# A change to a kernel

A Trainium2 kernel in raw Bass. Each change is traced through the code before it is run; then its result is given, and at the end why.

## The inputs

From the reference program:

~~~python
D_MODEL = 1024
BATCH = 1
SEQ = 128
DEPTH = 2
DEC_BATCH = 1
DEC_SEQ = 512
PAST_LEN = 128
GRID_W = 64
N_MIXERS = 2
N_CONV_LAYERS = (DEPTH + 1) // 2
N_SSD_LAYERS = DEPTH // 2
CONV_K = 31
SSM_INNER = 2 * D_MODEL
SSM_HEAD_DIM = 64
SSM_HEADS = SSM_INNER // SSM_HEAD_DIM
SSM_GROUPS = 4
HEADS_PER_GROUP = SSM_HEADS // SSM_GROUPS
D_STATE = 128
SSM_CONV_K = 5
SSM_CONV_DIM = SSM_INNER + 2 * SSM_GROUPS * D_STATE
SSM_IN_DIM = SSM_INNER + SSM_CONV_DIM + 2 * SSM_HEADS
SSD_CHUNK = 128
N_EXPERTS = 16
EXPERT_FF = D_MODEL
EC_CAPACITY_FACTOR = 2
ALPHA = (2 * DEPTH) ** 0.25
BETA = (8 * DEPTH) ** -0.25
LN_EPS = 1e-5
kernel_name = "hybrid_conv_ssd_ecmoe_diffusion_step"
~~~

The reference program's inputs, by name, type and shape:

~~~text
x_prompt: float32 [1, 128, 1024]
x_sample: float32 [1, 512, 1024]
state_ssd: float32 [1, 1, 2, 32, 64, 128]
c: float32 [1, 1024]
c_ctx: float32 [1024]
ada_w: float32 [2, 1024, 6144]
ada_b: float32 [2, 6144]
ln_mix_g: float32 [2, 1024]
ln_mix_b: float32 [2, 1024]
ln_ffn_g: float32 [2, 1024]
ln_ffn_b: float32 [2, 1024]
conv_pw1_w: float32 [1, 1024, 2048]
conv_pw1_b: float32 [1, 2048]
conv_dw_w: float32 [1, 31, 1024]
conv_dw_b: float32 [1, 1024]
conv_ln_g: float32 [1, 1024]
conv_ln_b: float32 [1, 1024]
conv_pw2_w: float32 [1, 1024, 1024]
conv_pw2_b: float32 [1, 1024]
ssd_in_w: float32 [1, 1024, 5184]
ssd_conv_w: float32 [1, 5, 3072]
ssd_conv_b: float32 [1, 3072]
ssd_dt_bias: float32 [1, 2, 32]
ssd_a_log: float32 [1, 2, 32]
ssd_d_skip: float32 [1, 32]
ssd_norm_w: float32 [1, 2048]
ssd_out_w: float32 [1, 2048, 1024]
router_w: float32 [2, 1024, 16]
moe_w_gate: float32 [2, 16, 1024, 1024]
moe_w_up: float32 [2, 16, 1024, 1024]
moe_w_down: float32 [2, 16, 1024, 1024]
~~~

## The kernel

This version passes the check below. Parts that the changes do not touch are left out, as marked.

~~~python
from contextlib import ExitStack
import numpy as np
import concourse.bass as bass
from concourse import mybir
F32 = mybir.dt.float32
F32R = mybir.dt.float32r
U32 = mybir.dt.uint32
ALU = mybir.AluOpType
ACT = mybir.ActivationFunctionType
AX = mybir.AxisListType
P = 128
D = 1024
KC = D // P
NS = 4
NT = 5
TOK = NT * P
SAMPLE = NS * P
DEPTH = 2
ALPHA = (2 * DEPTH) ** 0.25
# ... lines 20 to 31 left out
HG = 8
HD = 64
# ... lines 34 to 77 left out
C_ID, C_LE, C_GE, C_ONE, C_GT, C_LT, C_MEAN, C_FOLD = (i * P for i in range(8))
# ... lines 79 to 99 left out
    def sync(self, but=0):
        self.eng.wait_ge(self.sem, self.off + self.n - but)
def build(nc, w_stream, w_moe, x_in, params, consts, router, w_dt, ln_rows, pw2_b, ssd_rows, state_in, y_out, state_out,
          h_rows, z_rows):
    ctx = ExitStack()
    with ctx:
# ... lines 106 to 109 left out
        bank = [ctx.enter_context(nc.psum_tensor(f"bank{i}", [P, 512], F32)) for i in range(8)]
        ring, ring_low = [], []
        for i in range(R):
            slot_at = (nc.sbuf_base + 31) // 32 * 32
            ring.append(sb(f"ring{i}", [P, UNIT]))
            ring_low.append(nc.alloc_sbuf_tensor_at(f"ring_low{i}", [P, UNIT], F32R, offset=slot_at))
        X_at = (nc.sbuf_base + 31) // 32 * 32
        X = sb("X", [P, NT, D])
        hT_h = nc.alloc_sbuf_tensor_at("hT_h", [P, KC, TOK], F32R, offset=X_at)
        hT_at = (nc.sbuf_base + 31) // 32 * 32
        hT = sb("hT", [P, KC, TOK])
        hT_l = nc.alloc_sbuf_tensor_at("hT_l", [P, KC, TOK], F32R, offset=hT_at)
        cst_at = (nc.sbuf_base + 31) // 32 * 32
# ... lines 123 to 134 left out
        tmp = sb("tmp", [P, 2, 512])
# ... lines 136 to 138 left out
        scr = sb("scr", [P, SCR])
# ... lines 140 to 151 left out
        def take_r(name, stage, *shape):
# ... lines 153 to 155 left out
            return nc.alloc_sbuf_tensor_at(name, [P, *shape], F32R, offset=scr_at + 4 * o)
# ... lines 157 to 172 left out
        hid = tmp[:, :, :].rearrange("p a b -> p (a b)")
# ... lines 174 to 187 left out
        top_i = nc.alloc_sbuf_tensor_at("top_i", [P, CAP_S], U32, offset=scr_at + 4 * at["moe"])
        at["moe"] += CAP_S
        slot_i = nc.alloc_sbuf_tensor_at("slot_i", [P, EXPERTS], U32, offset=scr_at + 4 * at["moe"])
# ... lines 191 to 204 left out
        BT = take("ssd", TOK + 8)
        CT = take("ssd", TOK + 8)
        CB = take("ssd", TOK)
# ... lines 208 to 211 left out
        lead = da
# ... lines 213 to 223 left out
        Em = take("ssd", 4, TOK)
        at["ssd"] = mark
        xn = take("ssd", NT, D)
        at["ssd"] = mark
        yT_l = take_r("yT_l", "ssd", NT, 4, P)
        yT_h = take_r("yT_h", "ssd", 4, TOK)
        mark = at["ssd"]
        dtmp = take("ssd", 3, NT * 64)
        at["ssd"] = mark
        wo_h = take_r("wo_h", "ssd", 4, D)
        at["ssd"] = mark
        wz_h = take_r("wz_h", "ssd", KC, 512)
        wx_h = [nc.alloc_sbuf_tensor_at("wx_h0", [P, KC, P], F32R, offset=xw_at),
                nc.alloc_sbuf_tensor_at("wx_h1", [P, KC, P], F32R, offset=tmp_at)]
        o_sb = [ln_gb[:, i, :] for i in range(2)]
        def wo_high(g):
            return wo_h if g < GROUPS - 1 else ring_low[UNITS % R][:, :].rearrange("p (k n) -> p k n", n=D)
# ... lines 241 to 246 stand in the diff
        bar = [nc.alloc_sbuf_tensor_at("bar_f", [P, P], F32R, offset=cst_at + 4 * C_LT),
               nc.alloc_sbuf_tensor_at("bar_b", [P, P], F32R, offset=cst_at + 4 * C_GT)]
        ident = cst[:, C_ID:C_ID + P]
        m_le, m_ge = cst[:, C_LE:C_LE + P], cst[:, C_GE:C_GE + P]
        m_gt, m_lt = cst[:, C_GT:C_GT + P], cst[:, C_LT:C_LT + P]
        ones, mean_w = cst[:, C_ONE:C_ONE + P], cst[:, C_MEAN:C_MEAN + P]
        fold = cst[:, C_FOLD:C_FOLD + 2]
        row_f = cst[:, C_ROW:C_ROW + NT]
        def par_v(name, *shape):
            a, b = COLS[name]
            w = par[:, a:b]
            return w.rearrange("p (a b) -> p a b", b=shape[-1]) if shape else w
        ada_bT = par_v("ada_b")
        pw1_b = par_v("pw1_b")
        dw_w = par_v("dw_w", TAPS)
        dw_b = par_v("dw_b")
        cln_g, cln_b = par_v("cln_g"), par_v("cln_b")
        sc_w, sc_b = par_v("sc_w", STAPS), par_v("sc_b")
        norm_w = par_v("norm_w")
        cond = par_v("cond")
        ln_c = par_v("ln_c")
        landed = [sem(f"slot_landed{i}") for i in range(R)]
        ent_landed = [sem(f"ent_landed{i}") for i in range(NE)]
        gathered = [sem(f"gathered{i}") for i in range(2)]
        x_back = [sem(f"x_back{t}") for t in range(NT)]
        x_half = [sem(f"x_half{h}") for h in range(2)]
        o_added = [sem(f"o_added{i}") for i in range(2)]
        names = """tap_ready z_late route_tr pool_zero rows_loaded sq_zero first_landed xin_act rows_tr wo_high wo_low yT_low half_copied pool_step par_loaded cst_loaded ln_loaded ssdp_loaded state_loaded
            dve_step act_step fold_ready turn_mm turn_a turn_v adab_ready cond_ready ada_mm mrow_ready ada_tr mT_ready
            lgT_ready hT_tr hTs_ready hTp_ready gate_mm gate_ready pw1_done glu_a glu_sig conv_ready mean_mm centered
            sq_ready var_mm var_ready rstd_ready normed v_ready v_high v_low pw_high pw_low f_mm f_added ln_stat ln_normed x_ready
            logits_mm lg_ready exp_ready aff_ready top_ready slots_ready hback_tr hback_ready z_stored rows_stored
# ... lines 279 to 285 stand in the diff
        def y_bank(g, t):
            return bank[4 + t if t < NS else 3 if g == GROUPS - 1 else 4]
        def ada_bank(L, u):
            return bank[4 if L == 0 and u in (2, 3) else 4 + u % 2]
        def gate_part(stage):
            return 16 if stage % 2 == 0 else 40
        def shift_part(stage):
            return 0 if stage % 2 == 0 else 24
        def turn_pair(b, t):
            return {1: ((4, 5), (2, 3), (0, 1)), 3: ((4, 5), (6, 7), (2, 3))}.get(b, ((4, 5), (6, 7), (0, 1)))[t % 3]
        def turn_n(b, t):
            return NT * (b - 1) + t
        def turn_cols(b, k, t):
            if b == 2 * DEPTH:
                o = 2 * KC * (b - 1) + k
                return ln_c[:, o:o + 1], ln_c[:, o + KC:o + KC + 1]
            L, sh, c = b // 2, shift_part(b), int(t == NS)
            return mT[:, L, sh + 8 + k, c:c + 1], mT[:, L, sh + k, c:c + 1]
# ... lines 304 to 313 left out
        def glu(c, eng, step, gated, n_gated):
            step.eng.wait_ge(s["glu_a"], 2 * c + 2)
            step(eng.tensor_tensor(upad[:, c, 0:8, HALO:HALO + GRID_W], upad[:, c, 0:8, HALO:HALO + GRID_W],
                                   sig[:, c, 0:SAMPLE].rearrange("p (r w) -> p r w", w=GRID_W), ALU.mult))
            step(eng.tensor_tensor(upad[:, c, 8, HALO:PITCH], upad[:, c, 8, HALO:PITCH],
                                   sig[:, c, SAMPLE:SAMPLE + PITCH - HALO], ALU.mult))
            step.sync()
            eng.tensor_tensor(upad[:, c, 9, 0:PITCH - HALO], upad[:, c, 9, 0:PITCH - HALO],
                              sig[:, c, SAMPLE + GRID_W - HALO:TOK], ALU.mult).then_inc(gated, 1)
# ... lines 323 to 326 left out
        def _(sp):
# ... lines 328 to 357 left out
            def load_experts(L, before):
                for i in range(ENTRIES):
# ... lines 360 to 362 left out
                    elif i >= NE:
# ... lines 364 to 398 left out
        def _(pe):
# ... lines 400 to 460 left out
            def turn(b, t):
# ... lines 462 to 466 left out
                elif b == 1:
                    pe.wait_ge(s["f_added"], 8 if t < 2 else 10)
                elif b == 3:
# ... lines 470 to 478 left out
                src = xn if b == 2 else X
                for k in range(KC):
                    ins = pe.transpose(turned(b, k, t), src[:, t, k * P:(k + 1) * P], ident)
                    if k % 4 == 3:
                        ins.then_inc(s["turn_mm"], 1)
            def keep_busy(i, n):
                for _ in range(n):
                    pe.matmul(bank[i][:, :].rearrange("p (a b) -> p a b", b=P), ident,
                              ident.rearrange("p (a b) -> p a b", a=1).broadcast_to([P, 4, P]), start=True, stop=True)
# ... lines 488 to 496 left out
            def gates(b, b0=4):
                L, g0 = b // 2, gate_part(b)
                pe.wait_ge(s["mT_ready"], 96 if b == 0 else 48 * (L + 1))
                for c in range(2):
                    for h in range(2):
                        for i in range(4):
                            ins = pe.matmul(bank[b0 + 2 * c + h][:, i * P:(i + 1) * P],
                                            mT[:, L, g0 + 4 * h + i, c:c + 1].broadcast_to([P, P]), ident,
# ... lines 505 to 642 left out
            def moe(L):
# ... lines 644 to 685 left out
                for part, out in ((1, slice(0, CAP_S)), (0, slice(0, CAP_S)), (2, slice(CAP_S, SLOTS))):
                    p = slice(32 * part, 32 * part + EXPERTS)
                    n = out.stop - out.start
                    for c, src in enumerate((top_v[p, 0:n], top_f[p, 0:n])):
                        ins = pe.matmul(bank[(4, 5, 4)[part]][out, c * EXPERTS:(c + 1) * EXPERTS], src, ident[p, p],
# ... lines 691 to 725 left out
            def ssd_project(g, j):
# ... lines 727 to 729 left out
                if g and j < 2:
                    pe.wait_ge(s["exp_m"], 80 * g)
# ... lines 732 to 748 left out
            def turn_wait(g, q):
# ... lines 750 to 753 left out
                elif g:
                    pe.wait_ge(s["yT_low"], 4 * NT * g)
                return n
            def ssd_turn(g, q):
                n = turn_wait(g, q)
                pe.wait_ge(s["xf_ready"], 6 * g + q + 1)
                src = BT if q == 0 else cv[:, q % 2, :]
                for t in range(NT):
                    out = bank[4 + n % 2][:, t * P:(t + 1) * P] if t < NS else bank[6 + n % 2][:, 0:P]
                    ins = pe.transpose(out, src[:, tile_cols(t)], ident)
# ... lines 764 to 784 left out
            def turn_y(g, t):
                pe.wait_ge(s["y_z"], NT * g + t + 1)
                if t == 0:
                    pe.wait_ge(s["off_added"], 8 * (g + 1))
                    pe.wait_ge(s["prev_ready"], 8 * (g + 1))
# ... lines 790 to 817 left out
            def ssd_sums():
                pe.wait_ge(s["da_ready"], 1)
                for c in range(NT):
                    bk = bank[(7, 7, 6, 6, 5)[c]]
                    o = 192 * (c % 2)
                    pe.matmul(bk[:, o:o + 32], m_le, da[:, c, 0:32], start=True, stop=True)
                    pe.matmul(bk[:, o + 32:o + 64], m_ge, da[:, c, 32:64], start=True, stop=True)
                    pe.matmul(bk[:, o + 64:o + 96], m_gt, da[:, c, 0:32], start=True, stop=True)
                    pe.matmul(bk[:, o + 96:o + 128], m_lt, da[:, c, 32:64], start=True, stop=True)
                    pe.matmul(bk[:, o + 128:o + 192], ones, da[:, c, :], start=True, stop=True).then_inc(s["cum_mm"], 1)
                for c in range(NT):
                    bk, o = bank[4 + c // 3], (c % 3) * P + 192 * (c // 3)
                    for j in range(4):
                        dr = j % 2
                        ins = pe.matmul(bk[32 * j:32 * j + 32, o:o + P], da[:, c, 32 * dr:32 * dr + 32],
                                        m_le if dr == 0 else m_ge, start=True, stop=True)
                ins.then_inc(s["cumT_mm"], 1)
# ... lines 835 to 850 stand in the diff
                    if H >= 2:
# ... lines 852 to 858 stand in the diff
                    pe.wait_ge(s["raw_ready"], 6 * g + 6)
                else:
                    ssd_turn(g, 3)
                    pe.wait_ge(s["raw_ready"], 6)
                    pe.wait_ge(s["bar_ready"], 3)
                    seg(0)
                    seg(1)
                    ssd_turn(g, 4)
                    pe.wait_ge(s["xs_a"], 4)
                    pe.wait_ge(s["xs_v"], 4)
                    keep_busy(5, 2)
                    ssd_turn(g, 5)
                pe.wait_ge(s["xs_a"], TURNS * (g + 1))
                pe.wait_ge(s["xs_v"], TURNS * (g + 1))
                if g:
                    pe.wait_ge(s["out_added"], 10 * g - 1)
                for i in range(2 * HG):
                    if g and i == 1:
                        pe.wait_ge(s["out_added"], 10 * g)
                    if g or i >= 2:
                        seg(i)
                    if i >= 2:
                        z_part(g, i - 2)
                    if i >= 4 and i % 2 == 0:
                        ydiag(i // 2 - 2)
                z_part(g, 14)
                ydiag(HG - 2)
                z_part(g, 15)
                ydiag(HG - 1)
                pe.wait_ge(s["exp_m"], 80 * (g + 1))
                for i, (dr, c, off, stt, noff, nst, prev) in enumerate(scan_tasks()):
                    noff += 8 * g
                    nst += 8 * g
                    if off:
                        if noff % 8 < 2:
                            pe.wait_ge(s["yd_added"], HG * (g + 1))
                        else:
                            pe.wait_ge(s["off_added"], noff - 1)
                        pe.wait_ge(s["state_loaded"], 32 * (g + 1))
                        if prev:
                            pe.wait_ge(s["prev_ready"], 8 * g + prev)
                        pe.matmul(bank[4 + noff % 2][:, :], CT[:, tile_cols(c)], prevS[:, dr, :],
                                  start=True, stop=True).then_inc(s["off_mm"], 1)
                    if stt:
                        pe.wait_ge(s["xw_ready"], nst + 1)
                        if nst % 8 < 2:
                            pe.wait_ge(s["z_silu"], NT * g + 1 + nst % 8)
                        else:
                            pe.wait_ge(s["prev_ready"], nst - 1)
                        pe.matmul(bank[6 + nst % 2][:, :], Btok[:, c, :], xw[:, nst % 2, :], start=True, stop=True)\
                          .then_inc(s["st_mm"], 1)
# ... lines 910 to 959 left out
        def _(act):
            step = Steps(act, s["act_step"])
            A = nc.scalar.activation
            def ada_row(L, u):
# ... lines 964 to 966 left out
                A(mrow[:, u % 2, :], ada_bank(L, u)[:, :], ACT.Copy).then_inc(s["mrow_ready"], 1)
            def ada_bias(L, u):
# ... lines 969 to 971 left out
                for i in range(4):
                    c = 4 * ADA_COLS[L][u] + i
                    A(mT[:, L, c, :], ada_bank(L, u)[:, 2 * i:2 * i + 2], ACT.Identity,
                      bias=ada_bT[:, 48 * L + c:48 * L + c + 1]).then_inc(s["mT_ready"], 1)
            def pw1_evac(c):
                for part in range(2):
# ... lines 978 to 982 left out
                    if part == 0:
                        bias = pw1_b[:, c:c + 1]
                        step(A(upad[:, c, 0:8, HALO:HALO + GRID_W], a.rearrange("p (r w) -> p r w", w=GRID_W),
                               ACT.Identity, bias=bias))
                        step(A(upad[:, c, 8, HALO:PITCH], b[:, 0:PITCH - HALO], ACT.Identity, bias=bias))
                        step.sync()
                        A(upad[:, c, 9, 0:PITCH - HALO], b[:, GRID_W - HALO:P], ACT.Identity, bias=bias)\
                            .then_inc(s["glu_a"], 1)
                    else:
                        bias = pw1_b[:, 8 + c:9 + c]
                        step(A(sig[:, c, 0:SAMPLE], a, ACT.Sigmoid, bias=bias))
                        step.sync()
                        A(sig[:, c, SAMPLE:TOK], b, ACT.Sigmoid, bias=bias).then_inc(s["glu_a"], 1)
            def turn_evac(b, t):
# ... lines 997 to 1000 left out
                for k in range(4):
                    scale, bias = turn_cols(b, k, t)
                    A(hT[:, k, t * P:(t + 1) * P], turned(b, k, t), ACT.Identity, bias=bias, scale=scale)\
                        .then_inc(s["turn_a"], 1)
            def first_evac(k):
                act.wait_ge(s["mT_ready"], 8 if k < 4 else 16)
                act.wait_ge(s["hT_tr"], k + 1)
                A(hT[:, k, 0:SAMPLE], bank[(3, 6)[k % 2]][:, :], ACT.Identity, bias=mT[:, 0, k, 0:1],
                  scale=mT[:, 0, 8 + k, 0:1]).then_inc(s["hTs_ready"], 1)
            def gate_evac(b, b0=4):
                for i in range(4):
                    act.wait_ge(s["gate_mm"], 4 * b + i + 1)
                    A(gate_bc[:, i // 2, (i % 2) * 512:(i % 2 + 1) * 512], bank[b0 + i][:, :], ACT.Copy,
                      scale=1.0 if b == 0 else 1.0 / ALPHA).then_inc(s["gate_ready"], 1)
            def normalise(b, t):
# ... lines 1016 to 1019 left out
                step(A(nmean[:, 1, t:t + 1], nmean[:, 0, t:t + 1], ACT.Copy, scale=r))
                step.sync()
                A((xn if b == 1 else X)[:, t, :], X[:, t, :], ACT.Identity, bias=nmean[:, 1, t:t + 1], scale=r)\
# ... lines 1023 to 1053 left out
            def pw2_high(n):
# ... lines 1055 to 1057 left out
                A(pw_h[n // 2][:, 4 * (n % 2):4 * (n % 2) + 4, :], w, ACT.Copy).then_inc(s["pw_high"], 1)
# ... lines 1059 to 1069 left out
            for k in range(KC):
                act.wait_ge(s["normed"], k + 1)
                A(v[:, k, :], v[:, k, :], ACT.Silu, bias=cln_b[:, k:k + 1], scale=cln_g[:, k:k + 1])\
                    .then_inc(s["v_ready"], 1)
                act.wait_ge(s["v_ready"], k + 1)
                A(v_h[:, k, :], v[:, k, :], ACT.Copy).then_inc(s["v_high"], 1)
# ... lines 1076 to 1090 left out
            def gate_rows(b):
                for i in range(4):
# ... lines 1093 to 1095 left out
                    A(g80[r, c], bank[i][r, :], ACT.Copy, scale=1.0 / ALPHA).then_inc(s["gate_ready"], 1)
                for i, r in ((1, slice(96, 128)), (3, slice(96, 96 + CAP_P))):
                    o = 256 * (i // 2)
                    A(gq[r, o:o + 256], bank[i][r, 256:512], ACT.Copy, scale=1.0 / ALPHA).then_inc(s["gq_ready"], 1)
            def moe(L):
                b = 2 * L + 1
                act.wait_ge(s["lg_ready"], L + 1)
                A(lg, lg, ACT.Exp).then_inc(s["exp_ready"], 1)
                for n in range(2 * NT):
                    t, h = n // 2, n % 2
                    act.wait_ge(s["hback_tr"], 10 * L + n + 1)
                    A(rows[t][:, h * 512:(h + 1) * 512], bank[n % 4][:, :], ACT.Copy).then_inc(s["hback_ready"], 1)
# ... lines 1108 to 1112 left out
                A(xin[0][:, 0:4, 0:SLOTS], bank[6][:, 0:4 * SLOTS].rearrange("p (k c) -> p k c", c=SLOTS), ACT.Copy)\
# ... lines 1114 to 1118 left out
            def hT_split(t):
# ... lines 1120 to 1123 left out
                A(hT_h[:, :, c], hT[:, :, c], ACT.Copy).then_inc(s["hT_high"], 1)
            def wx_split(g, j):
# ... lines 1126 to 1130 left out
                elif g:
                    act.wait_ge(*((s["st_mm"], 8 * g), (s["off_added"], 8 * g))[j])
# ... lines 1133 to 1135 left out
                A(wx_h[j % 2][:, :, :], w[:, :, c0:c0 + P], ACT.Copy).then_inc(s["wx_high"], 1)
# ... lines 1137 to 1154 left out
            A(srow[:, 64:128], srow[:, 64:128], ACT.Exp).then_inc(s["dt_b"], 1)
            act.wait_ge(s["dt_a"], 2)
            A(dtmp[:, 1, :], dtmp[:, 1, :], ACT.Exp).then_inc(s["dt_b"], 1)
# ... lines 1158 to 1161 left out
            def ssd_raw(g, j):
# ... lines 1163 to 1169 left out
                step(A(raw[:, i % 2, 2:2 + half], bank[i % 2][:, 0:half], ACT.Copy))
                step(A(raw[:, i % 2, 2 + half:2 + SAMPLE], bank[2 + i % 2][:, 0:rest], ACT.Copy))
                step.sync()
                A(raw[:, i % 2, SAMPLE + 6:SAMPLE + 6 + P], bank[2 + i % 2][:, rest:half], ACT.Copy).then_inc(s["raw_ready"], 1)
                if g == 0:
# ... lines 1175 to 1180 left out
                    A(cv[:, i % 2, 0:TOK + 4], raw[:, i % 2, 0:TOK + 4], ACT.Identity, bias=sc_b[:, ch:ch + 1],
                      scale=sc_w[:, ch, 0:1]).then_inc(s["tap_ready"], 1)
            def ssd_silu(g, j):
# ... lines 1184 to 1187 left out
                if j == 1 and g:
                    act.wait_ge(s["off_mm"], 8 * g)
                dst = (BT, CT)[j][:, 0:TOK + 4] if j < 2 else cv[:, j % 2, 0:TOK + 4]
                A(dst, cv[:, i % 2, 0:TOK + 4], ACT.Silu).then_inc(s["xf_ready"], 1)
            def ssd_xs(g, q):
                n = TURNS * g + q
                act.wait_ge(s["xtr_mm"], n + 1)
                src = bank[4 + n % 2][:, :].rearrange("p (t c) -> p t c", c=P)
                if q == 0:
                    dst = Btok[:, 0:NS, :]
                    if g:
                        act.wait_ge(s["st_mm"], 8 * g)
                elif q == 1:
                    dst = CB[:, 0:SAMPLE].rearrange("p (t c) -> p t c", c=P)
                    act.wait_ge(s["w_ready"], HG * g)
                else:
                    dst = xs[:, 0:NS, (q - 2) * P:(q - 1) * P]
                    if g:
                        act.wait_ge(s["yd_added"], HG * g)
                        act.wait_ge(s["xw_ready"], 8 * g)
                A(dst, src, ACT.Copy).then_inc(s["xs_a"], 1)
# ... lines 1209 to 1216 left out
            def yT_evac(g, t):
                act.wait_ge(s["ytr_mm"], NT * g + t + 1)
                for i in range(4):
                    A(yT_h[:, i, t * P:(t + 1) * P], y_bank(g, t)[:, i * P:(i + 1) * P], ACT.Copy,
                      scale=norm_w[:, 4 * g + i:4 * g + i + 1]).then_inc(s["yT_ready"], 1)
            def wo_split(g):
# ... lines 1223 to 1228 left out
                for k in range(4):
                    A(wo_high(g)[:, k, :], ring[u % R][:, k * D:(k + 1) * D], ACT.Copy).then_inc(s["wo_high"], 1)
            def wz_split(g, c):
# ... lines 1232 to 1238 left out
                A(wz_h[:, 2 * c:2 * c + 2, :], w, ACT.Copy).then_inc(s["wz_high"], 1)
# ... lines 1240 to 1266 left out
                ssd_xs(g, 1)
                ssd_raw(g, 4)
                if g:
                    rms_sqrt(g - 1)
                ssd_silu(g, 3)
                ssd_xs(g, 2)
                ssd_raw(g, 5)
                ssd_silu(g, 4)
                ssd_xs(g, 3)
                ssd_silu(g, 5)
                ssd_xs(g, 4)
                ssd_xs(g, 5)
            def ssd_sums():
                for c in range(NT):
                    act.wait_ge(s["cum_mm"], NT)
                    act.wait_ge(s["cumT_mm"], 1)
                    o = 192 * (c % 2)
                    A(Ex[:, c, :], bank[(7, 7, 6, 6, 5)[c]][:, o:o + 192], ACT.Exp).then_inc(s["ex_ready"], 1)
                A(csT[0][:, :], bank[4][:, 0:3 * P], ACT.Copy).then_inc(s["csT_high"], 1)
                A(csT[1][:, :], bank[5][:, 192:192 + 2 * P], ACT.Copy).then_inc(s["csT_high"], 1)
                A(ident_r[:, :], ident, ACT.Copy).then_inc(s["bar_ready"], 1)
                A(bar[0][:, :], m_lt, ACT.Copy, scale=-1e30).then_inc(s["bar_ready"], 1)
                A(bar[1][:, :], m_gt, ACT.Copy, scale=-1e30).then_inc(s["bar_ready"], 1)
            def ssd_scan(g):
                if g:
                    act.wait_ge(s["out_mm"], 10 * g)
                for i in range(2 * HG):
                    if i < 4:
                        wz_split(g, i)
                    n = 16 * g + i
# ... lines 1297 to 1307 stand in the diff
                    z_silu(g, t)
            ssd_in(0)
            act.wait_ge(s["lead_ready"], 5)
            act.wait_ge(s["z_stored"], 16 * (2 * NT - 2))
            ssd_scan(0)
            for g in range(1, GROUPS):
                ssd_in(g)
                ssd_scan(g)
            wo_split(GROUPS - 1)
            z_silu(GROUPS - 1, 3)
            z_silu(GROUPS - 1, NS)
            for t in range(NT):
                yT_evac(GROUPS - 1, t)
            rms_sqrt(GROUPS - 1)
            for t in range(NS):
                normalise(2, t)
            for t in range(3):
# ... lines 1325 to 1337 left out
        def _(pool):
# ... lines 1339 to 1346 left out
            def scatter(E):
# ... lines 1348 to 1350 left out
                pool.indirect_dma_start(z_rows, bass.IndirectOffsetOnAxis(ap=slot_i[0:SLOTS, E % 16:E % 16 + 1], axis=0),
                                        out_sb[E % 2][0:SLOTS, :], None, compute_op=ALU.add)\
                    .then_inc(s["scattered"], 16)
            def x_store(b):
                for i, t in enumerate(XN_ORDER if b == 2 else range(NT)):
                    pool.wait_ge(s["x_ready"], NT * (b - 1) + i + 1)
                    pool.dma_start(z_rows[t * P:(t + 1) * P, :], (xn if b == 2 else X)[:, t, :])\
                        .then_inc(s["z_late" if b == 2 and i >= 3 else "z_stored"], 16)
            def moe(L):
# ... lines 1360 to 1368 left out
                pool.wait_ge(s["z_stored"], 16 * (NT * (2 * L + 1) - 2 * L))
# ... lines 1370 to 1382 left out
            def x_final(b):
                pool.wait_ge(s["ln_loaded"], 16 * b)
                pool.wait_ge(s["turn_mm"], 2 * (turn_n(b, NS) + 1))
                for t in range(NT):
                    pool_step(nc.gpsimd.tensor_tensor(X[:, t, :], X[:, t, :], ln_gb[:, 0, :], ALU.mult))
                    pool_step.sync()
                    nc.gpsimd.tensor_tensor(X[:, t, :], X[:, t, :], ln_gb[:, 1, :], ALU.add).then_inc(s["x_ready"], 1)
# ... lines 1390 to 1393 left out
            for b in range(1, 4):
# ... lines 1395 to 1405 left out
                def out_add(n):
# ... lines 1407 to 1409 left out
                    pool.indirect_dma_start(z_rows, bass.IndirectOffsetOnAxis(ap=row_i[:, n % NT:n % NT + 1], axis=0),
                                            o_sb[n % 2], None, compute_op=ALU.add).then_inc(o_added[n % 2], 16)
                for g in range(GROUPS):
                    for dr in range(2):
                        if g:
                            pool.wait_ge(s["off_mm"], 8 * g)
# ... lines 1416 to 1427 left out
                    for k, (dr, c) in enumerate([x[:2] for x in scan_tasks() if x[3]]):
                        n = 8 * g + k
                        if n >= 2:
                            pool.wait_ge(s["st_mm"], n - 1)
                        if n == 0:
                            pool.wait_ge(s["dt_c"], 1)
                        h0 = 32 * dr + HG * g
                        nc.gpsimd.tensor_tensor(
                            xw[:, n % 2, :].rearrange("p (h d) -> p h d", d=HD), xs[:, c, :].rearrange("p (h d) -> p h d", d=HD),
                            wst[:, c, h0:h0 + HG].rearrange("p (h d) -> p h d", d=1).broadcast_to([P, HG, HD]),
                            ALU.mult).then_inc(s["xw_ready"], 1)
                    for dr, n in ((1, 7), (0, 8)):
                        pool.wait_ge(s["prev_ready"], 8 * g + n)
                        pool.dma_start(state_out[dr, :, g * GC:(g + 1) * GC], prevS[:, dr, :]).then_inc(s["st_out"], 16)
        @block.vector
        def _(dve):
            V = nc.vector
            step = Steps(dve, s["dve_step"])
            def link(ins):
                step(ins)
                step.sync()
            def turn_evac(b, t):
                n = turn_n(b, t)
                dve.wait_ge(s["turn_mm"], 2 * n + 2)
                for k in range(4, KC):
                    scale, bias = turn_cols(b, k, t)
                    V.tensor_scalar(hT[:, k, t * P:(t + 1) * P], turned(b, k, t), scale, bias, ALU.mult, ALU.add)\
                     .then_inc(s["turn_v"], 1)
            def fold_ln():
                part = st[:, :, :, :].rearrange("p a b c -> p (a b c)")[:, 0:2 * KC]\
                    .rearrange("p (k c) -> p k c", c=2)
                for b in range(1, 2 * DEPTH):
                    L, sh, o = b // 2, shift_part(b), 2 * KC * (b - 1)
                    g, c = [ln_c[:, i:i + KC].rearrange("p (k c) -> p k c", c=1).broadcast_to([P, KC, 2])
                            for i in (o, o + KC)]
                    scale, bias = mT[:, L, sh + 8:sh + 16, :], mT[:, L, sh:sh + 8, :]
                    link(V.tensor_tensor(part, scale, c, ALU.mult))
                    step(V.tensor_tensor(bias, bias, part, ALU.add))
                    ins = V.tensor_tensor(scale, scale, g, ALU.mult)
                    if b < 2 * DEPTH - 1:
                        link(ins)
                    else:
                        link(ins)
                        V.tensor_copy(part[:, 0, :], part[:, 0, :]).then_inc(s["fold_ready"], 1)
            def first_evac(k):
                dve.wait_ge(s["mT_ready"], 8 if k < 4 else 16)
                dve.wait_ge(s["hT_tr"], k + 1)
                V.tensor_scalar(hT[:, k, SAMPLE:TOK], bank[7][:, 0:P], mT[:, 0, 8 + k, 1:2],
                                mT[:, 0, k, 1:2], ALU.mult, ALU.add).then_inc(s["hTp_ready"], 1)
            def residual(f, t, h, buf, out_sem):
                c = slice(h * 512, (h + 1) * 512)
                link(V.tensor_tensor(tmp[:, buf, :], f, gate_bc[:, int(t == NS), c], ALU.mult))
                V.tensor_tensor(X[:, t, c], X[:, t, c], tmp[:, buf, :], ALU.add).then_inc(out_sem, 1)
            def ln_stats(b, t):
# ... lines 1482 to 1485 left out
                link(V.bn_aggr(mv[:, t, :], st[:, t, :, :]))
                step(V.tensor_scalar(nmean[:, 0, t:t + 1], mv[:, t, 0:1], -1.0, None, ALU.mult))
                link(V.tensor_scalar(rst[:, t:t + 1], mv[:, t, 1:2], EPS / ALPHA ** 2 if b else EPS, None, ALU.add))
# ... lines 1489 to 1491 left out
            for L in range(DEPTH):
                for c in (8, 32):
                    V.tensor_scalar(ada_bT[:, 48 * L + c:48 * L + c + 8], ada_bT[:, 48 * L + c:48 * L + c + 8],
                                    1.0, None, ALU.add).then_inc(s["adab_ready"], 1)
            for k in range(KC):
                first_evac(k)
            for chunks in CONV_DVE:
                for c in chunks:
                    glu(c, V, step, s["glu_sig"], CONV_ORDER.index(c) + 1)
                for k in range(TAPS):
                    for j, c in enumerate(chunks):
                        out, shifted = taps(c)
                        if k == 0:
                            step(V.tensor_scalar(out, shifted(0), dw_w[:, c, 0:1], dw_b[:, c:c + 1], ALU.mult, ALU.add))
                            continue
                        step.sync(len(chunks) - 1 - (j if k == TAPS - 1 else 0))
                        ins = V.scalar_tensor_tensor(out, shifted(k), dw_w[:, c, k:k + 1], out, ALU.mult, ALU.add)
# ... lines 1509 to 1529 left out
            step(V.tensor_scalar(rstd[:, 0:SAMPLE], bank[1][:, :], EPS, None, ALU.add))
            link(V.tensor_scalar(rstd[:, SAMPLE:TOK], bank[3][:, 0:P], EPS, None, ALU.add))
# ... lines 1532 to 1536 left out
            for k in range(KC):
                V.tensor_tensor(v[:, k, :], v[:, k, :], rstd, ALU.mult).then_inc(s["normed"], 1)
# ... lines 1539 to 1545 left out
            for c in range(2):
                link(V.tensor_tensor(gb[c], pwb, gate_bc[:, c, :], ALU.mult))
            for t in range(NT):
                step(V.scalar_tensor_tensor(X[:, t, :], X[:, t, :], ALPHA, gb[int(t == NS)], ALU.mult, ALU.add))
# ... lines 1550 to 1568 left out
            def turn_blocks(dst, src, done):
                for o, _ in QUADS:
                    for q in range(0, P, 32):
                        V.transpose(dst[q:q + 32, :, o:o + 32],
                                    src[o:o + 32, :].rearrange("p (k c) -> p k c", c=P)[:, :, q:q + 32]).then_inc(done, 1)
# ... lines 1574 to 1578 left out
            def gated_hidden(E):
# ... lines 1580 to 1587 left out
                V.scalar_tensor_tensor(hid[h, 0:512], hid[h, 0:512], g, bank[b0 + 1][h, :], ALU.mult, ALU.mult)\
# ... lines 1589 to 1591 left out
                V.scalar_tensor_tensor(hid[h, 512:D], hid[h, 512:D], g, upc[h, :], ALU.mult, ALU.mult)\
# ... lines 1593 to 1598 left out
            def out_evac(E):
# ... lines 1600 to 1606 left out
                for i, (o, n) in enumerate(QUADS):
                    p, c = slice(96, 96 + n), slice((i % 2) * 256, (i % 2 + 1) * 256)
                    V.tensor_tensor(dst[o:o + n, 768:D], bank[6 + i // 2][p, c], gq[p, 256 * (i // 2):256 * (i // 2) + 256],
                                    ALU.mult).then_inc(s["out_ready"], 1)
                V.tensor_tensor(dst[h, 0:512], bank[6][h, :], g80[h, 0:512], ALU.mult).then_inc(s["out_ready"], 1)
                V.tensor_tensor(dst[h, 512:768], bank[7][h, 0:256], g80[h, 512:768], ALU.mult).then_inc(s["out_ready"], 1)
            def moe(L):
# ... lines 1614 to 1622 left out
                def bc(x):
                    return x.rearrange("p (t e) -> p t e", e=1).broadcast_to([P, NT, EXPERTS])
                link(V.tensor_reduce(small[:, 0, :], lgp, AX.X, ALU.max))
                V.tensor_tensor(lg, lgp, bc(small[:, 0, :]), ALU.subtract).then_inc(s["lg_ready"], 1)
                both = work[0:3 * 32, 0:SAMPLE // 2]
                link(V.memset(both, -1.0))
                dve.wait_ge(s["exp_ready"], L + 1)
                link(V.tensor_reduce(small[:, 1, :], lg, AX.X, ALU.add))
                link(V.reciprocal(small[:, 2, :], small[:, 1, :]))
                V.tensor_tensor(aff, lg, bc(small[:, 2, :]), ALU.mult).then_inc(s["aff_ready"], 1)
# ... lines 1633 to 1637 left out
                link(V.tensor_copy(work[64:64 + E, 0:P], bank[7][0:E, 0:P]))
                for r in range(CAP_S // 8):
                    top = top_v[0:3 * 32, 8 * r:8 * r + 8]
                    link(V.max(top, both))
                    link(V.max_index(top_i[0:3 * 32, 8 * r:8 * r + 8], top, both))
                    if r < CAP_S // 8 - 1:
                        link(V.match_replace(both, top, both, -1.0))
# ... lines 1645 to 1652 left out
                pick, gap = bank[4][ps, 2 * E:3 * E], work[ps, 4 * E:5 * E]
                step(V.tensor_scalar(slot_i[pp, :], bank[4][pp, E:2 * E], float(SAMPLE), None, ALU.add))
                dve.wait_ge(s["route_tr"], 5 * L + 5)
                link(V.tensor_copy(work[ps, 0:2 * E], bank[5][ps, 4 * E:6 * E]))
                link(V.scalar_tensor_tensor(gap, ia, -float(half), ib, ALU.add, ALU.subtract))
                link(V.tensor_tensor(pick, va, vb, ALU.is_ge))
                link(V.tensor_tensor(pick, pick, gap, ALU.mult))
                V.scalar_tensor_tensor(slot_i[ps, :], pick, float(half), ib, ALU.add, ALU.add).then_inc(s["slots_ready"], 1)
# ... lines 1661 to 1712 left out
            rowb = srow[:, 0:64].rearrange("p (t h) -> p t h", t=1).broadcast_to([P, NT, 64])
            arow = srow[:, 64:128].rearrange("p (t h) -> p t h", t=1).broadcast_to([P, NT, 64])
            V.tensor_tensor(dt, bank[3][:, 0:NT * 64].rearrange("p (t h) -> p t h", h=64), rowb, ALU.add).then_inc(s["dt_a"], 1)
            dve.wait_ge(s["dt_a"], 1)
            link(V.tensor_scalar(w2[0], dt, -1.0, None, ALU.mult))
# ... lines 1718 to 1720 left out
            link(V.tensor_scalar(w2[0], w2[1], 1.0, None, ALU.add))
            V.tensor_copy(w2[2], w2[0]).then_inc(s["dt_a"], 1)
            link(V.tensor_scalar(w2[0], w2[0], -1.0, None, ALU.add))
# ... lines 1724 to 1727 left out
            link(V.tensor_scalar(w2[0], w2[0], 1e-30, None, ALU.max))
            link(V.reciprocal(w2[0], w2[0]))
            step(V.tensor_tensor(w2[0], w2[0], w2[2], ALU.mult))
            step.sync()
            link(V.tensor_tensor(w2[0], w2[0], da, ALU.add))
            link(V.tensor_tensor(w2[0], w2[0], w2[1], ALU.mult))
            link(V.scalar_tensor_tensor(dt, dt, 0.0, w2[0], ALU.max, ALU.add))
            V.scalar_tensor_tensor(da, dt, -1.0, arow, ALU.mult, ALU.mult).then_inc(s["da_ready"], 1)
            V.tensor_scalar(w2[0], dt, 1e-38, None, ALU.max).then_inc(s["dt_a"], 1)
            step(V.tensor_tensor(hsel[:, :], ident[:, 0:64], ident[:, 64:128], ALU.add))
            def x_final(t):
# ... lines 1739 to 1741 left out
                link(V.tensor_tensor(xn[:, t, :], xn[:, t, :], ln_gb[:, 0, :], ALU.mult))
                V.tensor_tensor(xn[:, t, :], xn[:, t, :], ln_gb[:, 1, :], ALU.add).then_inc(s["x_ready"], 1)
            def conv(g, j):
# ... lines 1745 to 1756 left out
                else:
                    step(V.tensor_scalar(o, raw[:, i % 2, 0:TOK + 4], sc_w[:, ch, 0:1], sc_b[:, ch:ch + 1],
                                         ALU.mult, ALU.add))
                for k in range(1, STAPS):
                    step.sync()
                    ins = V.scalar_tensor_tensor(o, raw[:, i % 2, k:k + TOK + 4], sc_w[:, ch, k:k + 1], o, ALU.mult, ALU.add)
# ... lines 1763 to 1766 left out
            def xs_evac(g, q):
                n = TURNS * g + q
                dve.wait_ge(s["xtr_mm"], n + 1)
                dst = Btok[:, NS, :] if q == 0 else CB[:, SAMPLE:TOK] if q == 1 else xs[:, NS, (q - 2) * P:(q - 1) * P]
                if g and q == 0:
                    dve.wait_ge(s["st_mm"], 8 * g)
                if g and q == 1:
                    dve.wait_ge(s["w_ready"], HG * g)
                if g and q == 2:
                    dve.wait_ge(s["yd_added"], HG * g)
                    dve.wait_ge(s["xw_ready"], 8 * g)
                V.tensor_copy(dst, bank[6 + n % 2][:, 0:P]).then_inc(s["xs_v"], 1)
            def gate_y(g, t):
                dve.wait_ge(s["z_silu"], NT * g + t + 1)
                V.tensor_tensor(Y[:, t, :], Y[:, t, :], zt[:, t, :], ALU.mult).then_inc(s["y_z"], 1)
            def norm_y(g):
# ... lines 1783 to 1785 left out
                for t in range(NT):
                    link(V.tensor_tensor_reduce(out=Y[:, t, :], in0=Y[:, t, :], in1=Y[:, t, :], scale=1.0,
                                                scalar=0.0, op0=ALU.mult, op1=ALU.add, accum_out=rms[:, 0, t:t + 1]))
                link(V.tensor_scalar(rms[:, 1, :], rms[:, 0, :], 1.0 / GC, EPS, ALU.mult, ALU.add))
                V.reciprocal(rms[:, 1, :], rms[:, 1, :]).then_inc(s["rms_a"], 1)
            def yT_rest(g, t):
                dve.wait_ge(s["yT_ready"], 4 * (NT * g + t + 1))
                for i in range(4):
                    c = 4 * g + i
                    V.scalar_tensor_tensor(yT_l[:, t, i, :],
                                           y_bank(g, t)[:, i * P:(i + 1) * P], norm_w[:, c:c + 1],
                                           yT_h[:, i, t * P:(t + 1) * P].bitcast(F32), ALU.mult, ALU.subtract)\
# ... lines 1798 to 1853 left out
            def ssd_sums():
                dve.wait_ge(s["ex_ready"], 5)
                V.tensor_tensor(wst, dt, Ex[:, :, 64:128], ALU.mult).then_inc(s["dt_c"], 1)
                dve.wait_ge(s["dt_b"], 4)
                dve.wait_ge(s["csT_high"], 2)
                for c in range(NT):
                    o = 192 * (c % 2)
                    V.tensor_tensor(lead[:, c, :], w2[0][:, c, :], bank[(7, 7, 6, 6, 5)[c]][:, o:o + 64],
                                    ALU.subtract).then_inc(s["lead_ready"], 1)
                half = slice(64, P)
                for q in range(2):
                    V.tensor_tensor(csT[q][half, :], bank[4 + q][half, 192 * q:192 * q + (3 - q) * P], csT[q][half, :].bitcast(F32),
                                    ALU.subtract).then_inc(s["csT_ready"], 1)
            def ssd_scan(g):
                def y_evac(h):
                    H = HG * g + h
                    dve.wait_ge(s["yd_mm"], H + 1)
                    V.scalar_tensor_tensor(Y[:, :, h * HD:(h + 1) * HD], xs[:, :, h * HD:(h + 1) * HD],
# ... lines 1872 to 1882 stand in the diff
                    if h == 1:
                        wz_rest(g, 2)
# ... lines 1885 to 1895 stand in the diff
                y_evac(HG - 1)
                dve.wait_ge(s["yd_added"], HG * (g + 1))
                dve.wait_ge(s["state_loaded"], 32 * (g + 1))
                for dr, c, off, stt, noff, nst, prev in scan_tasks():
                    noff += 8 * g
                    nst += 8 * g
                    h0 = 32 * dr + HG * g
                    def bc(x):
                        return x.rearrange("p (h d) -> p h d", d=1).broadcast_to([P, HG, HD])
                    if prev:
                        dve.wait_ge(s["prev_ready"], 8 * g + prev)
                    if off:
                        dve.wait_ge(s["off_mm"], noff + 1)
                        if noff:
                            dve.wait_ge(s["off_added"], noff)
                        tm = tmp[:, noff % 2, :]
                        link(V.tensor_tensor(tm.rearrange("p (h d) -> p h d", d=HD),
                                             bank[4 + noff % 2][:, :].rearrange("p (h d) -> p h d", d=HD),
                                             bc(Ex[:, c, h0:h0 + HG]), ALU.mult))
                        V.tensor_tensor(Y[:, c, :], Y[:, c, :], tm, ALU.add).then_inc(s["off_added"], 1)
                    if stt:
                        pv = prevS[:, dr, :]
                        own = bank[6 + nst % 2][:, :]
                        dve.wait_ge(s["st_mm"], nst + 1)
                        if off:
                            link(V.tensor_tensor(pv.rearrange("p (h d) -> p h d", d=HD), pv.rearrange("p (h d) -> p h d", d=HD),
                                                 bc(Ex[:, c, 128 + h0:128 + h0 + HG]), ALU.mult))
                            V.tensor_tensor(pv, pv, own, ALU.add).then_inc(s["prev_ready"], 1)
                        else:
                            V.tensor_copy(pv, own).then_inc(s["prev_ready"], 1)
                dve.wait_ge(s["off_added"], 8 * (g + 1))
            def out_scaled(g, i, dst):
# ... lines 1928 to 1930 left out
                return V.scalar_tensor_tensor(dst, bank[i % 4][:, :], rms[:, 1, t:t + 1],
                                              gate_bc[:, int(t == NS), c], ALU.mult, ALU.mult)
# ... lines 1933 to 1949 left out
            def ssd_last():
# ... lines 1951 to 1962 left out
                for i in range(2 * NT):
                    t, h = i // 2, i % 2
                    c = slice(h * 512, (h + 1) * 512)
                    out_scaled(g, i, tmp[:, h, :]).then_inc(s["out_added"], 1)
# ... lines 1967 to 1969 left out
                    step(V.tensor_tensor(X[:, t, c], X[:, t, c], tmp[:, h, :], ALU.add))
# ... lines 1971 to 1991 left out
def kernel(**inputs):
# ... lines 1993 to 2048 left out
    state = a["state_ssd"][0, 0].transpose(0, 3, 1, 2).reshape(2, P, HEADS * HD)
# ... lines 2050 to 2058 left out
    args.append(nc.dram_tensor("state_out", (2, P, HEADS * HD), F32, kind="ExternalOutput").ap())
# ... lines 2060 to 2064 left out
    st = r.results[0]["state_out"].reshape(2, P, HEADS, HD).transpose(0, 2, 3, 1)
    return (np.ascontiguousarray(y[NS]).reshape(1, P, D), np.ascontiguousarray(y[:NS]).reshape(1, SAMPLE, D),
            np.ascontiguousarray(st)[None, None])
~~~

## The check

Each version is built for the chip and then run in the instruction-level simulator with its race detector on. The run must end, and the outputs must be finite and agree with the reference within bounds. A version can fail by a data race, a semaphore race, a deadlock, NaN or inf, wrong values, a read of memory that it has not written, or a refusal by the build. The simulator fills memory that was never written with NaN and refuses most reads of bytes that still belong to an earlier tile.

## Change 1, to the kernel above

~~~diff
--- before.py
+++ after.py
@@ -241,6 +241,7 @@
         def tile_cols(t):
             o = t * P + (4 if t == NS else 0)
             return slice(o, o + P)
+        EmF = [Em[:, 0, :], Em[:, 2, :], tmp[:, :, :].rearrange("p a b -> p (a b)")[:, 0:TOK]]
         csT = [nc.alloc_sbuf_tensor_at("csT_a", [P, 3 * P], F32R, offset=cst_at + 4 * C_LE), nc.alloc_sbuf_tensor_at("csT_b", [P, 2 * P], F32R, offset=par_at)]
         hsel = nc.alloc_sbuf_tensor_at("hsel", [P, 64], F32R, offset=par_at + 8 * P)
         ident_r = nc.alloc_sbuf_tensor_at("ident_r", [P, P], F32R, offset=cst_at + 4 * C_MEAN)
@@ -279,7 +280,7 @@
             row_ready xin_ready ent_done up_copied gq_ready silu_ready hid_ready hidT_ready out_ready scattered
             dtr_mm dt_a dt_b dt_c da_ready cum_mm ex_ready cumT_mm csT_high csT_ready lead_ready bar_ready cproj_mm raw_ready cconv_ready xf_ready xtr_mm xs_a xs_v
             z_mm z_silu hT_high hT_low wx_high wx_low wz_high wz_low y_z rms_a rms_b ytr_mm yT_ready out_mm out_added
-            seg_mm exp_m w_ready yd_mm yd_added xw_ready off_mm off_added st_mm prev_ready
+            seg_mm f_masked exp_m w_ready yd_mm yd_added xw_ready off_mm off_added st_mm prev_ready
             st_out y_stored""".split()
         s = {n: sem(n) for n in names}
         block = ctx.enter_context(nc.Block())
@@ -835,16 +836,19 @@
             def ssd_scan(g):
                 def seg(i):
                     n = 16 * g + i
-                    if n >= 2:
+                    if n >= 2 and i % 2:
                         pe.wait_ge(s["exp_m"], NT * (n - 1))
+                    elif n >= 2:
+                        pe.wait_ge(s["f_masked"], n // 2)
                     j = 32 * (i % 2) + HG * g + i // 2
                     pick = hsel[:, j:j + 1].broadcast_to([P, P])
                     eye = ident_r[:, :].rearrange("p (a b) -> p a b", a=1)
                     for q in range(2):
                         out = bank[2 * q + n % 2][:, 0:(3 - q) * P]
-                        pe.matmul(out.rearrange("p (a b) -> p a b", b=P), bar[i % 2][:, :],
-                                  eye.broadcast_to([P, 3 - q, P]), start=True, stop=False)
-                        ins = pe.matmul(out, pick, csT[q][:, :], start=False, stop=True)
+                        if i % 2:
+                            pe.matmul(out.rearrange("p (a b) -> p a b", b=P), bar[1][:, :],
+                                      eye.broadcast_to([P, 3 - q, P]), start=True, stop=False)
+                        ins = pe.matmul(out, pick, csT[q][:, :], start=i % 2 == 0, stop=True)
                     ins.then_inc(s["seg_mm"], 1)
                 def ydiag(h):
                     H = HG * g + h
@@ -852,7 +856,7 @@
                         pe.wait_ge(s["yd_added"], H - 1)
                     pe.wait_ge(s["w_ready"], H + 1)
                     for c in range(NT):
-                        ins = pe.matmul(bank[4 + h % 2][:, c * HD:(c + 1) * HD], Em[:, 2 * (h % 2), c * P:(c + 1) * P],
+                        ins = pe.matmul(bank[4 + h % 2][:, c * HD:(c + 1) * HD], EmF[h % 3][:, c * P:(c + 1) * P],
                                         xs[:, c, h * HD:(h + 1) * HD], start=True, stop=True)
                     ins.then_inc(s["yd_mm"], 1)
                 if g:
@@ -1297,11 +1301,16 @@
                     H = HG * g + i // 2
                     if H >= 2:
                         act.wait_ge(s["yd_mm"], H - 1)
-                    act.wait_ge(s["seg_mm"], n + 1)
+                    if i % 2:
+                        act.wait_ge(s["seg_mm"], n + 1)
+                    else:
+                        act.wait_ge(s["f_masked"], H + 1)
                     j = 32 * (i % 2) + H
+                    em = Em[:, i % 4, :] if i % 2 else EmF[i // 2 % 3]
                     for c in range(NT):
-                        src = bank[2 * (c // 3) + n % 2][:, (c % 3) * P:(c % 3 + 1) * P]
-                        A(Em[:, i % 4, c * P:(c + 1) * P], src, ACT.Exp, bias=lead[:, c, j:j + 1]).then_inc(s["exp_m"], 1)
+                        out = em[:, c * P:(c + 1) * P]
+                        src = bank[2 * (c // 3) + 1][:, (c % 3) * P:(c % 3 + 1) * P] if i % 2 else out
+                        A(out, src, ACT.Exp, bias=lead[:, c, j:j + 1]).then_inc(s["exp_m"], 1)
                 if g == 0:
                     act.wait_ge(s["z_late"], 32)
                 for t in range(3):
@@ -1872,11 +1881,26 @@
                                            srow[:, 128 + H:129 + H],
                                            bank[4 + h % 2][:, 0:NT * HD].rearrange("p (t d) -> p t d", d=HD),
                                            ALU.mult, ALU.add).then_inc(s["yd_added"], 1)
+                def mask_f(h):
+                    H = HG * g + h
+                    dve.wait_ge(s["seg_mm"], 2 * H + 1)
+                    if h >= 3:
+                        dve.wait_ge(s["yd_mm"], H - 2)
+                    if h == 0:
+                        dve.wait_ge(s["bar_ready"], 2)
+                    for q in range(2):
+                        n = 3 - q
+                        ins = V.tensor_tensor(EmF[h % 3][:, 3 * P * q:3 * P * q + n * P].rearrange("p (a b) -> p a b", b=P),
+                                              bank[2 * q][:, 0:n * P].rearrange("p (a b) -> p a b", b=P),
+                                              bar[0][:, :].bitcast(F32).rearrange("p (a b) -> p a b", a=1).broadcast_to([P, n, P]),
+                                              ALU.add)
+                    ins.then_inc(s["f_masked"], 1)
                 dve.wait_ge(s["xs_a"], TURNS * (g + 1))
                 dve.wait_ge(s["xs_v"], TURNS * (g + 1))
                 if g:
                     dve.wait_ge(s["ytr_mm"], NT * g)
                     dve.wait_ge(s["rms_a"], g)
+                mask_f(0)
                 wz_rest(g, 0)
                 wz_rest(g, 1)
                 for h in range(HG):
@@ -1885,11 +1909,13 @@
                         wz_rest(g, 3)
                     if g == 0 and h in (2, 4):
                         x_final(XN_ORDER[3 + (h - 2) // 2])
+                    if h < HG - 1:
+                        mask_f(h + 1)
                     n = 16 * g + 2 * h
-                    a = 2 * (h % 2)
+                    w = EmF[h % 3]
                     dve.wait_ge(s["exp_m"], NT * (n + 2))
-                    link(V.tensor_tensor(Em[:, a, :], Em[:, a, :], Em[:, a + 1, :], ALU.add))
-                    V.tensor_tensor(Em[:, a, :], Em[:, a, :], CB, ALU.mult).then_inc(s["w_ready"], 1)
+                    link(V.tensor_tensor(w, w, Em[:, 2 * (h % 2) + 1, :], ALU.add))
+                    V.tensor_tensor(w, w, CB, ALU.mult).then_inc(s["w_ready"], 1)
                     if h >= 2:
                         y_evac(h - 2)
                 y_evac(HG - 2)
~~~

### Trace

1. The hunks in order.
   - Hunk 1 adds `EmF`: three [P, 640] views, namely `Em[:, 0, :]`, `Em[:, 2, :]` and the first 640 of the 1024 columns of `tmp`.
   - Hunk 2 adds the semaphore `f_masked`.
   - Hunk 3 (PE `seg`): even `i` waits on `f_masked` and drops the `bar` matmul, so `pick` × `csT` carries `start=True`. Banks are 0 and 2 for even `n`, 1 and 3 for odd.
   - Hunk 4: `ydiag` reads `EmF[h % 3]`.
   - Hunk 5 (ACT): even `i` waits `f_masked` and does Exp in place on `EmF`; odd `i` reads banks 1 and 3.
   - Hunk 6 (DVE) adds `mask_f(h)`: two `tensor_tensor` adds of banks 0 and 2 with `bar[0]` into `EmF[h % 3]`. `mask_f(0)` is called ahead of the `wz_rest` calls.
   - Hunk 7 calls `mask_f(h + 1)` in the loop and builds the weights in `EmF[h % 3]`.

2. `EmF` bounds and the semaphore. 640 of 1024 columns fit, and 3*P*1 + 2*P = 640 for q = 1. No SBUF is added. The semaphore adds one name; the total is not printed.

3. Does `seg` wait for the right mask? At n = 2H, `f_masked >= n // 2 = H` means masks 0..H-1 are done, so banks 0 and 2 are free. First trip n = 0: no wait. Middle, g = 0, i = 6: `f_masked >= 3`. Last, g = 3, i = 14: n = 62, wait 31. For odd n, `exp_m >= 5*(n-1)` covers Exp n-2, the last reader of banks 1 and 3. `exp_m` still gains 5 per n. `start=True` clears bits over the bank for a single matmul, so no stale sum is added. Closed.

4. Can the loops deadlock? `mask_f(h + 1)` needs `seg_mm >= 2H + 3`, so PE must pass seg(2h+2). Before that PE meets ydiag(h-2), through the trip i = 2h, which wants `w_ready >= H - 1`, set by DVE trip h-2. seg(2h+2) wants `f_masked >= H + 1`, set by the mask called a trip earlier. seg(2h+1) wants Exp through 2h-1, which needs `yd_mm` of ydiag(h-3), earlier segs and earlier masks. For h = 6, mask 7 wants `yd_mm` of ydiag(4), issued at PE trip i = 12, before seg(14). The printed waits give no cycle; the wait lines inside `z_part` are left out.

5. Reuse of `EmF` between heads: `mask_f(h)`, h >= 3, waits `yd_mm >= H - 2`, which is ydiag(h-3), the last reader of that slot. Head 5 reuses `tmp` after ydiag(2). The scan's `tm` write in `tmp` follows `yd_added >= HG*(g+1)`, after all ydiag reads. The next `wx_h1` write in `tmp` waits `off_added >= 8*g`. On the way in, project reads of `wx_h1` precede the segs on PE, whose matmuls complete in program order per the Trainium skill's TensorE page, and `mask_f(2)` waits a later seg. Closed.

6. Who else owns the bytes of `Em[:, 0, :]` when `mask_f(0)` writes in g = 0? `Em = take("ssd", 4, TOK)`, then `at["ssd"] = mark`, then `xn = take("ssd", NT, D)`. So both start at one address; `Em[:, 0, :]` is columns 0..639 of `xn` tile 0. That tile is read by Pool's DMA `pool.dma_start(z_rows[...], (xn if b == 2 else X)[:, t, :])`, finishing with `z_stored`.
   The old guard is on ACT: `act.wait_ge(s["z_stored"], 16 * (2 * NT - 2))`, 128, eight stores: five of b = 1 and the first three of b = 2. The last two of `XN_ORDER` are finished during g = 0's loop itself, so the first three are the ones under `Em`. Formerly ACT's Exp was the first writer of `Em`, behind that wait, and DVE touched it only behind `exp_m`.

7. Does DVE inherit that wait now? Before `mask_f(0)` writes it waits `xs_a >= 6`, `xs_v >= 6`, `seg_mm >= 1` and `bar_ready >= 2`. ACT posts the six `xs_a` in `ssd_in(0)`, ahead of the `z_stored` wait. `bar_ready` also comes before it, since PE needs `bar_ready >= 3` for seg(0) in its `ssd_in`-side stretch, before turns 4 and 5 whose evacuations ACT performs in `ssd_in(0)`. PE's own printed waits for seg(0) are `raw_ready` and `bar_ready`. None carries the DMA's completion. `mask_f(1)` falls after `wz_rest(g, 0)`, whose wait lines are left out. So `mask_f(0)` overwrites a DMA source with no printed order between them. Some DVE lines before the scan are left out, but no shown line there needs `z_stored`.

8. Is `f_masked` sound for both halves? `mask_f` issues q = 0 with no semaphore, then q = 1, and `ins.then_inc(s["f_masked"], 1)` sits on the q = 1 add only. The Trainium skill's VectorE page says the DRAIN is not a data-visibility fence: a follower may see the tail of the previous op's write stale without a semaphore. ACT then reads columns 0..383, written by q = 0, on the strength of q = 1's increment. PE likewise may overwrite bank 0 by the next even seg on the strength of that increment. In `glu` the file uses `step.sync()` before the last increment for this shape; here there is none. A second unordered pair, at every head, if q = 1's increment does not cover q = 0's add.

9. Is the added mask the same matrix? Old: `pe.matmul(out, bar[0], eye)` gives `bar[0].T`. New: `bar[0][:, :]` is added untransposed. Orientation: `pe.matmul(bk, m_le, da)` must be an inclusive forward sum, so `m_le[k, i]` is 1 for k <= i and `m_lt[p, c]` is 1 for p < c. In `ydiag` the weights are `lhsT`, so partitions are sources and columns are outputs; forward must bar p > c. The old transpose bars exactly c < p. The new add bars p < c: the wrong triangle. The kept side has cs[l] - cs[s] >= 0 with decays negative, so Exp grows, giving wrong values and perhaps inf.

10. Operand legality of the mask add: one PSUM input, one SBUF input bitcast to F32, SBUF output. Legal on VectorE. `bar_ready >= 2` covers `ident_r` and `bar[0]`.

11. Weighing. The transposed mask is certain to spoil the forward head weights, but shows only after Exp and the outputs. Before that, the first `mask_f(0)` writes bytes that the `xn` store still may read, and its q = 0 half reaches ACT with no semaphore of its own. With the race detector on, the unordered write over the store's source is met first. Forecast: a data race, with wrong or non-finite values behind it.

Verdict before the run: it fails with a data race (chance of passing: 3 in 100).

### Result

The version failed with a data race.

~~~text
RaceCondition: Single-core race (core 0)
WRITE(scr) without proper synchronization with prior op READ(scr) that updates z_stored to 96, but this WRITE only waited on z_stored >= 80. The prior op is SDMA packets on SWDGE queue 0 (qPoolDynamic) engines 0,1,2,3,4,5,6,7,8,9,10,11,12,13,14,15 (#43 on engine 0).
Prior Instruction I-14057 :  PL DMACopy wait:S[x_ready]>=6 out=[dt.float32@z_rows_set+262144:[[1024, 128], [1, 1024]]] in=[dt.float32@scr_set+16160:[[23328, 128], [1, 1024]]] queue=qPoolDynamic mode=Copy oob_is_err=True cce_op=AluOpType.bypass single_packet=False ant_dge_precooked=False  update:S[z_stored]+=16
Current Instruction I-16258 : DVE TensorTensor wait:S[bar_ready]>=2 out=[dt.float32@scr_set+16672:[[23328, 128], [1, 384]]] in=[dt.float32@bank0_set:[[512, 128], [1, 384]], dt.float32@bar_f_70_set:[[128, 128], [0, 3], [1, 128]]] op=AluOpType.add 
~~~

## Trying a fix

Step 7 found it: DVE's first mask add writes `scr` at 16672, inside the 1024 columns from 16160 that the store raising `z_stored` to 96 reads; DVE had waited for 80 only. Likely offset-based reuse also needs ACT's `out_mm` guard. Step 9 is mended too, and step 8's halves get a sync between them.

~~~diff
--- before.py
+++ after.py
@@ -1888,11 +1888,14 @@
                         dve.wait_ge(s["yd_mm"], H - 2)
                     if h == 0:
-                        dve.wait_ge(s["bar_ready"], 2)
+                        dve.wait_ge(s["bar_ready"], 3)
                     for q in range(2):
                         n = 3 - q
                         ins = V.tensor_tensor(EmF[h % 3][:, 3 * P * q:3 * P * q + n * P].rearrange("p (a b) -> p a b", b=P),
                                               bank[2 * q][:, 0:n * P].rearrange("p (a b) -> p a b", b=P),
-                                              bar[0][:, :].bitcast(F32).rearrange("p (a b) -> p a b", a=1).broadcast_to([P, n, P]),
+                                              bar[1][:, :].bitcast(F32).rearrange("p (a b) -> p a b", a=1).broadcast_to([P, n, P]),
                                               ALU.add)
+                        if q == 0:
+                            step(ins)
+                            step.sync()
                     ins.then_inc(s["f_masked"], 1)
                 dve.wait_ge(s["xs_a"], TURNS * (g + 1))
@@ -1901,4 +1904,8 @@
                     dve.wait_ge(s["ytr_mm"], NT * g)
                     dve.wait_ge(s["rms_a"], g)
+                if g:
+                    dve.wait_ge(s["out_mm"], 10 * g)
+                else:
+                    dve.wait_ge(s["z_stored"], 16 * (2 * NT - 2))
                 mask_f(0)
                 wz_rest(g, 0)
~~~

The wait for 128 covers all eight stores, and needs nothing from the scan; `out_mm` is complete before seg(0), which `mask_f(0)` awaits anyway. The first half is now finished before the second starts. `bar[1]` is `m_gt` scaled, the transpose that the dropped matmul made of `m_lt`, ready at a count of 3. The risk is a left-out user of `tmp` or of the bytes under `Em`. Chance of passing: 77 in 100.

The patched version passed the check.

The patched version passed, but was not run on a chip. The `z_stored` wait cures the reported race and gives up the start of `mask_f(0)` ahead of the eight stores in g = 0. The pass agrees with `bar[1]` and the sync between halves, but tests neither alone. The `out_mm` wait was a guess at left-out lines; it may be order that was not needed.

## Why change 1 failed

The rule: an engine's write over bytes that a DMA reads must be ordered after that DMA's reads are complete, for instance by the writing engine's wait on its full increment or by a wait on something that another engine raises after such a wait. It comes from the message. The Trainium skill's overview says the engines are unsynchronized, and its DMA page that only the full increment tells that a transfer is complete.

In the passing kernel ACT's Exp wrote `Em` first, behind its wait for eight stores, and DVE touched `Em` only behind `exp_m`.

A chip could store masked scores in `z_rows`; how often is not run.

The trace in hindsight. Steps 6 and 7 decided it: the bytes under `Em` are shared with `xn`, and ACT's wait does not reach DVE.
Step 6 is false in "both start at one address" and in "`Em[:, 0, :]` is columns 0..639 of `xn` tile 0". The store's target is row 256 of `z_rows`, so its source at 16160 is tile 2 and `xn` starts at 14112. `Em` starts at column 512 of tile 2: its first 640 columns are 512 of tile 2 and 128 of tile 3.
Step 8's "A second unordered pair, at every head" is wrong: the increment sits on the q = 1 add, which completes after the q = 0 add in VectorE's strict FIFO queue, so a wait on it covers both halves. The patched version also puts a sync between the two halves.
Step 9's transposed mask was likely real: the old matmul gave `bar[0].T`, and the new add took `bar[0]` as stored. The patched version adds `bar[1]`, made from `m_gt`, and its values passed; the wrong mask was never run to its outputs.
Steps 4 and 7 leaned on left-out lines in `z_part`, `wz_rest` and before the scan.

To carry over. When a change makes a different engine the first writer of a buffer that overlays an older one, check that its first write is ordered after the old buffer's DMA reads, here `z_stored` to 128, by its own wait or through an engine that has waited for them, as `exp_m` did before.
